# A change to a kernel

A Trainium2 kernel in Tile for eight cores. Each change is traced through the code before it is run; then its result is given, and at the end why.

## The inputs

From the reference program:

~~~python
D_MODEL = 1024
BATCH = 1
SEQ = 1024
DEPTH = 1
CHUNK = 64
PLE_DIM = 256
EPS = 1e-6
LRU_WIDTH = D_MODEL // 2
LRU_BLOCKS = 8
LRU_BLOCK = LRU_WIDTH // LRU_BLOCKS
CONV_WIDTH = 4
LRU_C = 8.0
N_Q_HEADS = 8
N_KV_HEADS = 2
HEAD_DIM = 64
Q_GROUP = N_Q_HEADS // N_KV_HEADS
WINDOW = 128
WINDOW_CHUNKS = WINDOW // CHUNK
ATTN_WIDTH = N_Q_HEADS * HEAD_DIM
KV_WIDTH = N_KV_HEADS * HEAD_DIM
MIX_WIDTH = LRU_WIDTH + ATTN_WIDTH
IN_WIDTH = 2 * LRU_WIDTH + ATTN_WIDTH + 2 * KV_WIDTH
D_FF = 4 * D_MODEL
NEG_INF = -1e30
kernel_name = "hymba_rglru_swa_sink_alibi_block"
_drawn_inputs = setup_float32
def setup_float32(seed: int = 0) -> dict:
    key = jax.random.key(0)
    ks = jax.random.split(key, 24)
    f32 = jnp.float32
    def nrm(k, shape, scale):
        return jax.random.normal(k, shape, f32) * scale
    def gain(k, shape):
        return 1.0 + 0.05 * jax.random.normal(k, shape, f32)
    a0 = jax.random.uniform(ks[10], (DEPTH, LRU_WIDTH), f32, 0.9, 0.999)
    base = a0 ** (1.0 / LRU_C)
    lam = jnp.log(base) - jnp.log1p(-base)
    return {
        "x": nrm(ks[0], (BATCH, SEQ, D_MODEL), 1.0),
        "p": nrm(ks[1], (DEPTH, BATCH, SEQ, PLE_DIM), 1.0),
        "g_mix": gain(ks[2], (DEPTH, D_MODEL)),
        "w_in": nrm(ks[3], (DEPTH, D_MODEL, IN_WIDTH), D_MODEL ** -0.5),
        "w_conv": nrm(ks[4], (DEPTH, CONV_WIDTH, LRU_WIDTH), CONV_WIDTH ** -0.5),
        "b_conv": nrm(ks[5], (DEPTH, LRU_WIDTH), 0.02),
        "w_lru_a": nrm(ks[6], (DEPTH, LRU_BLOCKS, LRU_BLOCK, LRU_BLOCK), LRU_BLOCK ** -0.5),
        "b_lru_a": nrm(ks[7], (DEPTH, LRU_WIDTH), 0.02),
        "w_lru_i": nrm(ks[8], (DEPTH, LRU_BLOCKS, LRU_BLOCK, LRU_BLOCK), LRU_BLOCK ** -0.5),
        "b_lru_i": nrm(ks[9], (DEPTH, LRU_WIDTH), 0.02),
        "lru_lambda": lam,
        "sinks": nrm(ks[11], (DEPTH, N_Q_HEADS), 0.5),
        "g_lru_out": gain(ks[12], (DEPTH, LRU_WIDTH)),
        "g_attn_out": gain(ks[13], (DEPTH, ATTN_WIDTH)),
        "w_out": nrm(ks[14], (DEPTH, MIX_WIDTH, D_MODEL), MIX_WIDTH ** -0.5),
        "g_ffn": gain(ks[15], (DEPTH, D_MODEL)),
        "w_ff1": nrm(ks[16], (DEPTH, D_MODEL, D_FF), D_MODEL ** -0.5),
        "w_ff2": nrm(ks[17], (DEPTH, D_FF, D_MODEL), D_FF ** -0.5),
        "g_ple": gain(ks[18], (DEPTH, D_MODEL)),
        "w_ple_gate": nrm(ks[19], (DEPTH, D_MODEL, D_MODEL), D_MODEL ** -0.5),
        "w_ple_proj": nrm(ks[20], (DEPTH, PLE_DIM, D_MODEL), PLE_DIM ** -0.5),
        "g_final": gain(ks[21], (D_MODEL,)),
    }
def setup_float32(seed=0):
    import zlib
    import numpy as np
    out = dict(_drawn_inputs(seed))
    spreads = {}
    factors = {'b_lru_a': 21.369, 'b_lru_i': 8.0, 'g_ple': 25.929}
    for name, (base, spread) in spreads.items():
        noise = np.random.default_rng([zlib.crc32(name.encode()), seed]).standard_normal(out[name].shape)
        drawn = base * np.exp(spread * noise) if base else spread * noise
        out[name] = __import__('jax').numpy.asarray(drawn.astype(out[name].dtype))
    for name, factor in factors.items():
        out[name] = (out[name] * factor).astype(out[name].dtype)
    return out
def setup_inputs():
    return {k: jnp.asarray(v).astype(jnp.bfloat16) for k, v in setup_float32(0).items()}
~~~

## The kernel

This version passes the check below.

~~~python
import numpy as np
import ml_dtypes
import concourse.bass as bass
from concourse import mybir
from concourse.libnrt import PhysicalAddress, get_dma_mask_from_physical, logical_to_physical_core_id
from concourse.masks import make_identity
F32 = mybir.dt.float32
BF = mybir.dt.bfloat16
ALU = mybir.AluOpType
ACT = mybir.ActivationFunctionType
AX = mybir.AxisListType
POOL = mybir.EngineType.Pool
GROUPS = [list(range(8))]
EPS = 1e-6
def input_shard_spec():
    return {
        "p": (None, None, ("core_a", "core_b", "hbm"), None),
        "w_ff1": (None, None, "hbm"),
        "w_ff2": (None, "hbm", None),
    }
def _bias_table():
    q = np.arange(64)[:, None]
    k = np.arange(128)[None, :]
    dist = np.abs(64 + q - k).astype(np.float32)
    slopes = 2.0 ** (-np.arange(1, 9, dtype=np.float32))
    b = -slopes[:, None, None] * dist[None]
    tab = np.zeros((8, 2, 64, 8, 128), np.float32)
    b = b.reshape(4, 2, 64, 128).transpose(1, 0, 2, 3).reshape(8, 64, 128)
    tab[:] = b.transpose(1, 0, 2)[None, None]
    tab[0, 0, :, :, :64] = -1e30
    return tab.reshape(8, 128, 1024).astype(ml_dtypes.bfloat16)
def _rank_table():
    t = np.zeros((8, 128, 16), np.float32)
    for r in range(8):
        t[r, :, 0] = 0.0 if r == 0 else 1.0
        if r:
            t[r, :, 1 + r - 1] = 1.0
    return t
def kernel(tc, ins, outs):
    nc = tc.nc
    out = outs[0]
    V, S, G, T = nc.vector, nc.scalar, nc.gpsimd, nc.tensor
    bias_d = nc.inline_tensor(_bias_table(), name="bias_tab")
    rank_d = nc.inline_tensor(_rank_table(), name="rank_tab")
    pid = nc.partition_id()
    HAND = {mybir.EngineType.PE, mybir.EngineType.Activation, mybir.EngineType.DVE}
    with tc.sbuf_pool(name="sb", bufs=1) as sb, tc.psum_pool(name="ps", bufs=8) as ps, \
            tc.sbuf_pool(name="rlp", bufs=2) as rlp, tc.manual_schedule(engines=HAND):
        def st(name, shape, dt=F32, tag=None):
            return sb.tile(shape, dt, name=name, tag=tag or name)
        def bank(name, dt=F32):
            n = 512 if dt == F32 else 1024
            return ps.tile([128, n], dt, name=name, tag="bank")
        def bc(v, n, m):
            return v.unsqueeze(2).to_broadcast([128, n, m])
        def v2(ap):
            return ap.rearrange("p (c t) -> p c t", c=2)
        def v4(ap):
            return ap.rearrange("p (c t) -> p c t", c=4)
        cg = st("cg", [64, 128])
        hxr = st("hxr", [128, 8, 128], BF)
        pxr = st("pxr", [128, 8, 128], BF)
        ev = [st("ev%d" % i, [128, 7, 256], BF) for i in range(4)]
        x_in = ins["x"][0]
        xo = st("xo", [128, 1024], BF)
        xh = st("xh", [64, 1024], BF)
        nc.sync.dma_start(out=xo[:], in_=x_in[bass.ds(pid * 128, 128), :])
        nc.sync.dma_start(out=xh[:], in_=x_in[bass.ds((pid + 7) % 8 * 128 + 64, 64), :])
        C = {}
        def consts(tile, eng, names):
            row = 0
            for nm, n in names:
                if nm == "w_conv":
                    s_ = ins[nm][0].rearrange("t (c p) -> (t c) p", p=128)
                else:
                    s_ = ins[nm][0].rearrange("(k p) -> k p", p=128)
                eng.dma_start(out=tile[row:row + n, :], in_=s_)
                C[nm] = (tile, row, n)
                row += n
            return row
        cA = st("cA", [32, 128], BF)
        nA = consts(cA, S, (("g_mix", 8), ("w_conv", 16), ("b_conv", 4)))
        cB = st("cB", [16, 128], BF)
        cC = st("cC", [24, 128], BF)
        ones = st("ones", [128, 128], BF)
        V.memset(ones[:], 1.0)
        identf = st("identf", [128, 128])
        identb = st("identb", [128, 128], BF)
        identz = st("identz", [128, 512], BF)
        make_identity(nc, identf[:])
        G.tensor_copy(identb[:], identf[:])
        G.tensor_copy(identz[:, 0:128], identf[:])
        nB = consts(cB, G, (("lru_lambda", 4),))
        brow = st("brow", [1, 2, 512], BF)
        G.dma_start(out=brow[:, 0, :], in_=ins["b_lru_a"][0:1, :])
        G.dma_start(out=brow[:, 1, :], in_=ins["b_lru_i"][0:1, :])
        S.activation(ev[3][:].rearrange("p r f -> p (r f)").rearrange("p (a f) -> p a f", f=128), ones[:].unsqueeze(1).to_broadcast([128, 14, 128]), ACT.Copy, scale=0.0)
        wga = st("wga", [128, 4, 64], BF)
        wgi = st("wgi", [128, 4, 64], BF)
        S.dma_start(out=wga[:], in_=ins["w_lru_a"][0].rearrange("(c h) i o -> (h i) c o", h=2))
        sink = st("sink", [128, 8], BF)
        biast = st("biast", [128, 1024], BF)
        rk = st("rk", [128, 16])
        w_in_d = ins["w_in"][0].rearrange("(k p) n -> p k n", p=128)
        w_lx = st("w_lx", [128, 8, 512], BF)
        w_q = st("w_q", [128, 8, 512], BF)
        w_kv = st("w_kv", [128, 8, 256], BF)
        w_lg = st("w_lg", [128, 8, 512], BF)
        nc.sync.dma_start(out=w_lx[:], in_=w_in_d[:, :, 0:512])
        nc.sync.dma_start(out=rk[:], in_=rank_d[bass.ds(pid, 1), :, :].rearrange("o p f -> (o p) f"))
        nc.sync.dma_start(out=wgi[:], in_=ins["w_lru_i"][0].rearrange("(c h) i o -> (h i) c o", h=2))
        nc.sync.dma_start(out=w_kv[:], in_=w_in_d[:, :, 1536:1792])
        nc.sync.dma_start(out=w_lg[:], in_=w_in_d[:, :, 512:1024])
        nc.sync.dma_start(out=w_q[:], in_=w_in_d[:, :, 1024:1536])
        nc.sync.dma_start(out=biast[:], in_=bias_d[bass.ds(pid, 1), :, :].rearrange("o p f -> (o p) f"))
        nc.sync.dma_start(out=sink[:], in_=ins["sinks"][0:1, :].to_broadcast([128, 8]))
        nC = consts(cC, nc.sync, (("g_lru_out", 4), ("g_attn_out", 4), ("g_ffn", 8), ("g_ple", 8)))
        p_in = st("p_in", [128, 256], BF)
        w_pp = st("w_pp", [128, 2, 1024], BF)
        nc.sync.dma_start(out=p_in[:], in_=ins["p"][0, 0])
        nc.sync.dma_start(out=w_pp[:], in_=ins["w_ple_proj"][0].rearrange("(k p) n -> p k n", p=128))
        wo_a = st("wo_a", [128, 4, 1024], BF)
        wo_l = st("wo_l", [128, 4, 1024], BF)
        wo_d = ins["w_out"][0].rearrange("(k p) n -> p k n", p=128)
        w1 = [st("w1_%d" % i, [128, 8, 512], BF) for i in range(4)]
        w1_d = ins["w_ff1"][0].rearrange("(k p) n -> p k n", p=128)
        mhalf = st("mhalf", [128, 1])
        V.memset(mhalf[:], -0.5)
        V.memset(identz[:, 128:512], 0.0)
        bda = st("bda", [128, 4, 128], BF)
        bdi = st("bdi", [128, 4, 128], BF)
        V.memset(bda[:], 0.0)
        V.memset(bdi[:], 0.0)
        onz = st("onz", [1, 512], BF)
        V.memset(onz[:, 128:512], 0.0)
        V.memset(onz[:, 0:128], 1.0)
        onesf = st("onesf", [128, 128])
        V.memset(onesf[:], 1.0)
        zer = st("zer", [128, 128])
        V.memset(zer[:], 0.0)
        for i in range(2):
            V.memset(ev[i][:], 0.0)
        G.memset(ev[2][:], 0.0)
        wrm = bank("wrm")
        def warm(n, rhs):
            for _ in range(n):
                T.matmul(wrm[:, 0:rhs.shape[-1]], identb[:], rhs, start=True, stop=True)
        warm(9, identz[:])
        junk = st("junk", [128, 1024], BF)
        junk2 = st("junk2", [128, 512], BF)
        ss0 = st("ss0", [128, 2])
        ssh = st("ssh", [64, 2])
        r0 = st("r0", [128, 1])
        rh = st("rh", [64, 1])
        hT = st("hT", [128, 8, 192], BF)
        xn = st("xn", [128, 1024], BF)
        xnh = st("xnh", [64, 1024], BF)
        CC = {}
        def cv(nm):
            t_, a, n = C[nm]
            return CC[id(t_)][:, a:a + n]
        def rnorm(xt, np_, ss, r_):
            S.activation(junk[0:np_, 0:512], xt[:, 0:512], ACT.Square, accum_out=ss[:, 0:1])
            V.scalar_tensor_tensor(junk2[0:np_, :], xt[:, 512:1024], 1.0, xt[:, 512:1024], ALU.mult, ALU.mult, accum_out=ss[:, 1:2])
            V.tensor_scalar(r_[:], ss[:, 0:1], ss[:, 1:2], 1024 * EPS, ALU.add, ALU.add)
            G.tensor_tensor(r_[:], r_[:], mhalf[0:np_, :], ALU.pow)
        rnorm(xo, 128, ss0, r0)
        rnorm(xh, 64, ssh, rh)
        V.tensor_scalar(xn[:], xo[:], r0[:], 32.0, ALU.mult, ALU.mult)
        cps = bank("cps", BF)
        T.transpose(cps[:, 0:nA], cA[0:nA, :], identb[0:nA, 0:nA])
        T.transpose(cps[:, 32:32 + nB], cB[0:nB, :], identb[0:nB, 0:nB])
        ccA = st("ccA", [128, 32])
        ccB = st("ccB", [128, 16])
        CC[id(cA)] = ccA
        CC[id(cB)] = ccB
        t0 = [bank("t0a", BF), bank("t0b", BF)]
        for k in range(8):
            T.transpose(t0[k // 4][:, 128 * (k % 4):128 * (k % 4) + 128], xn[:, 128 * k:128 * k + 128], identb[:])
        V.tensor_copy(ccA[:, 0:nA], cps[:, 0:nA])
        V.tensor_copy(ccB[:, 0:nB], cps[:, 32:32 + nB])
        V.tensor_scalar(xnh[:], xh[:], rh[:], 32.0, ALU.mult, ALU.mult)
        t1 = bank("t1", BF)
        for k in range(8):
            T.transpose(t1[:, 64 * k:64 * k + 64], xnh[:, 128 * k:128 * k + 128], identb[0:64, 0:64])
        gab = [bank("gab%d" % i) for i in range(2)]
        H = [slice(0, 2), slice(2, 4)]
        def gate(hh, w, c):
            return gab[hh][:, 256 * w + 128 * c:256 * w + 128 * c + 128]
        for hh in range(2):
            for w in range(2):
                for c in range(2):
                    c4 = 2 * hh + c
                    if w == 0 and c == 0:
                        T.matmul(gab[hh][:], brow[0:1, w, 128 * c4:128 * c4 + 128], onz[:], start=True, stop=False, skip_group_check=True)
                    else:
                        T.matmul(gate(hh, w, c), brow[0:1, w, 128 * c4:128 * c4 + 128], ones[0:1, :], start=False, stop=False, skip_group_check=True)
        warm(1, identz[:])
        gm = cv("g_mix")
        lam = cv("lru_lambda")
        la0 = st("la0", [128, 4])
        la1 = st("la1", [128, 4])
        la2 = st("la2", [128, 4])
        la3 = st("la3", [128, 4])
        c8h = st("c8h", [128, 4])
        dmy = st("dmy", [128, 1])
        epsb = st("epsb", [128, 1])
        diag = st("diag", [128, 16, 128], BF)
        def mkdiag(c, eng):
            for t in range(4):
                eng.tensor_scalar(diag[:, 4 * t + c, :], identb[:], cv("w_conv")[:, 4 * t + c:4 * t + c + 1], None, ALU.mult)
        mkdiag(2, G)
        mkdiag(3, G)
        V.tensor_tensor(hT[:, 0:4, 64:192], v4(t0[0][:, 0:512]), bc(gm[:, 0:4], 4, 128), ALU.mult)
        for k in range(4, 8):
            S.activation(hT[:, k, 64:192], t0[1][:, 128 * (k - 4):128 * (k - 4) + 128], ACT.Copy, scale=gm[:, k:k + 1])
        V.tensor_scalar(la0[:], lam, -1.0, None, ALU.mult)
        V.tensor_tensor(la0[:], la0[:], lam, ALU.min)
        V.tensor_tensor(hT[:, :, 0:64], t1[:, 0:512].rearrange("p (k t) -> p k t", k=8), bc(gm, 8, 64), ALU.mult)
        S.activation(la1[:], la0[:], ACT.Exp)
        S.activation(la3[:], la1[:], ACT.Ln, bias=onesf[:, 0:1])
        S.activation(dmy[:], onesf[:, 0:1], ACT.Tanh)
        m4 = st("m4", [128, 4])
        V.tensor_scalar(m4[:], lam, 0.0, 4.0, ALU.min, ALU.mult)
        mkdiag(0, V)
        V.tensor_scalar(la2[:], la1[:], 1.0, None, ALU.add)
        dgs = [(diag[:, 4 * t + 1, :], cv("w_conv")[:, 4 * t + 1:4 * t + 2]) for t in range(4)]
        V.tensor_scalar(dgs[0][0], identb[:], dgs[0][1], None, ALU.mult)
        V.tensor_scalar(la2[:], la2[:], -1.0, 1e-30, ALU.add, ALU.add)
        V.tensor_scalar(dgs[1][0], identb[:], dgs[1][1], None, ALU.mult)
        V.reciprocal(la2[:], la2[:])
        V.tensor_scalar(dgs[2][0], identb[:], dgs[2][1], None, ALU.mult)
        V.tensor_tensor(la2[:], la2[:], la1[:], ALU.mult)
        V.tensor_scalar(dgs[3][0], identb[:], dgs[3][1], None, ALU.mult)
        with tc.collective(replica_groups=GROUPS, shared_outs=[cg[:], hxr[:], pxr[:]] + [e[:] for e in ev], sems=7) as cc:
            s_cg, s_hx, s_px, s_o0, s_o1, s_o2, s_o3 = cc.sems
            s_out = [s_o0, s_o1, s_o2, s_o3]
            lxb = st("lxb", [128, 4, 131], BF)
            lxp = [bank("lxp0"), bank("lxp1")]
            for hh in range(2):
                for c in range(2):
                    for k in range(8):
                        T.matmul(lxp[hh][:, 131 * c:131 * c + 131], w_lx[:, k, 128 * (2 * hh + c):128 * (2 * hh + c) + 128], hT[:, k, 61:192], start=(k == 0), stop=(k == 7))
            def lx_out(hh):
                V.tensor_copy(lxb[:, H[hh], :], v2(lxp[hh][:, 0:262]))
                V.tensor_scalar(lxb[:, H[hh], 0:3], lxb[:, H[hh], 0:3], rk[:, 0:1], None, ALU.mult)
            kvb = bank("kvb")
            def vproj(c):
                for k in range(8):
                    T.matmul(kvb[:, 192 + 128 * c:320 + 128 * c], hT[:, k, 64 * c:64 * c + 128], w_kv[:, k, 128:256], start=(k == 0), stop=(k == 7))
            cvb = [bank("cvb0"), bank("cvb1")]
            lxc = st("lxc", [128, 4, 128], BF)
            def conv(hh):
                for c in range(2):
                    for t in range(4):
                        T.matmul(cvb[hh][:, 128 * c:128 * c + 128], diag[:, 4 * t + 2 * hh + c, :], lxb[:, 2 * hh + c, t:t + 128], start=(t == 0), stop=(t == 3))
            def conv_out(hh):
                V.tensor_tensor(lxc[:, H[hh], :], v2(cvb[hh][:, 0:256]), bc(cv("b_conv")[:, H[hh]], 2, 128), ALU.add)
            def mkbd(bd, wg):
                for h in range(2):
                    V.tensor_copy(bd[64 * h:64 * h + 64, :, 64 * h:64 * h + 64], wg[64 * h:64 * h + 64])
            lx_out(0)
            V.scalar_tensor_tensor(la3[:], la3[:], 1e-30, la2[:], ALU.add, ALU.mult)
            mkbd(bda, wga)
            conv(0)
            vproj(0)
            lx_out(1)
            conv(1)
            V.scalar_tensor_tensor(c8h[:], la3[:], -4.0, m4[:], ALU.mult, ALU.add)
            conv_out(0)
            mkbd(bdi, wgi)
            conv_out(1)
            qT = st("qT", [128, 4, 128], BF)
            for hh in range(2):
                for w, bd in enumerate((bda, bdi)):
                    for c in range(2):
                        T.matmul(gate(hh, w, c), bd[:, 2 * hh + c, :], lxc[:, 2 * hh + c, :], start=False, stop=True, skip_group_check=True)
            lgb = bank("lgb")
            for c in range(4):
                for k in range(8):
                    T.matmul(lgb[:, 128 * c:128 * c + 128], w_lg[:, k, 128 * c:128 * c + 128], hT[:, k, 64:192], start=(k == 0), stop=(k == 7))
            for k in range(8):
                T.matmul(kvb[:, 0:192], w_kv[:, k, 0:128], hT[:, k, :], start=(k == 0), stop=(k == 7))
            vproj(1)
            ta = st("ta", [128, 4, 128])
            ti = st("ti", [128, 4, 128])
            la = st("la", [128, 4, 128])
            aa = st("aa", [128, 4, 128])
            th = st("th", [128, 4, 128])
            q2 = st("q2", [128, 4, 128])
            w_a = st("w_a", [128, 4, 128])
            bt = st("bt", [128, 4, 128])
            hl = st("hl", [128, 4, 128])
            ac = st("ac", [128, 4, 128])
            ab = st("ab", [128, 2, 4])
            kT = st("kT", [128, 192], BF)
            kTs = st("kTs", [128, 192], BF)
            vv = st("vv", [128, 2, 128], BF)
            for hh in range(2):
                S.activation(ta[:, H[hh], :], v2(gab[hh][:, 0:256]), ACT.Tanh, scale=0.5)
                V.scalar_tensor_tensor(la[:, H[hh], :], ta[:, H[hh], :], 1.0, bc(c8h[:, H[hh]], 2, 128), ALU.add, ALU.mult)
                S.activation(ti[:, H[hh], :], v2(gab[hh][:, 256:512]), ACT.Tanh, scale=0.5)
                G.tensor_tensor(bt[:, H[hh], :], ti[:, H[hh], :], lxc[:, H[hh], :], ALU.mult)
                G.tensor_tensor(bt[:, H[hh], :], bt[:, H[hh], :], lxc[:, H[hh], :], ALU.add)
            qb = bank("qb")
            ksb = bank("ksb")
            def qproj(j):
                for k in range(8):
                    T.matmul(qb[:, 128 * j:128 * j + 128], w_q[:, k, 128 * j:128 + 128 * j], hT[:, k, 64:192], start=(k == 0), stop=(k == 7))
            for hh in range(2):
                S.activation(aa[:, H[hh], :], la[:, H[hh], :], ACT.Exp)
                S.activation(th[:, H[hh], :], la[:, H[hh], :], ACT.Tanh, scale=-1.0)
                V.tensor_tensor(q2[:, H[hh], :], aa[:, H[hh], :], aa[:, H[hh], :], ALU.mult)
            for hh in range(2):
                V.scalar_tensor_tensor(w_a[:, H[hh], :], q2[:, H[hh], :], 1.0, th[:, H[hh], :], ALU.add, ALU.mult)
            V.tensor_copy(kT[:], kvb[:, 0:192])
            qproj(0)
            qproj(1)
            for g in range(2):
                T.matmul(ksb[64 * g:64 * g + 64, 0:192], identb[:, 64 - 64 * g:128 - 64 * g], kT[:], start=True, stop=True, skip_group_check=True)
            qproj(2)
            qproj(3)
            ptp = bank("ptp", BF)
            pT2 = st("pT2", [128, 2, 128], BF)
            for k in range(2):
                T.transpose(ptp[:, 128 * k:128 * k + 128], p_in[:, 128 * k:128 * k + 128], identb[:])
            for c in range(2):
                V.tensor_tensor_scan(ac[:, c, :], aa[:, c, :], zer[:], 1.0, ALU.mult, ALU.add)
            for hh in range(2):
                S.activation(w_a[:, H[hh], :], w_a[:, H[hh], :], ACT.Sqrt, scale=0.25)
            lgh = st("lgh", [128, 512], tag="ta")
            u = st("u", [128, 512], tag="th")
            S.activation(u[:], lgb[:], ACT.Square, scale=0.21145921592589)
            S.activation(lgh[:], lgb[:], ACT.Copy, scale=0.5)
            G.tensor_tensor(u[:], u[:], lgh[:], ALU.mult)
            G.tensor_tensor(u[:], u[:], lgh[:], ALU.add)
            S.activation(kTs[:], ksb[:, 0:192], ACT.Copy)
            S.activation(vv[:], v2(kvb[:, 192:448]), ACT.Copy)
            S.activation(qT[:], v4(qb[:]), ACT.Copy, scale=0.125)
            S.activation(pT2[:], v2(ptp[:, 0:256]), ACT.Copy)
            S.activation(dmy[:], onesf[:, 0:1], ACT.Tanh)
            sk = [bank("sc0"), bank("sc1")]
            def scores(g):
                T.matmul(sk[g][:], identb[:], biast[:, 512 * g:512 * g + 512], start=True, stop=False, skip_group_check=True)
                for j in range(4):
                    kk = kT if j // 2 == g else kTs
                    for c in range(2):
                        T.matmul(sk[g][64 * c:64 * c + 64, 128 * j:128 * j + 128], qT[64 * g:64 * g + 64, j, 64 * c:64 * c + 64],
                                 kk[64 * g:64 * g + 64, 64 * c:64 * c + 128], start=False, stop=True, skip_group_check=True)
            for hh in range(2):
                V.tensor_tensor(bt[:, H[hh], :], bt[:, H[hh], :], w_a[:, H[hh], :], ALU.mult)
            for c in range(4):
                V.tensor_tensor_scan(hl[:, c, :], aa[:, c, :], bt[:, c, :], 0.0, ALU.mult, ALU.add)
            for c in range(2, 4):
                V.tensor_tensor_scan(ac[:, c, :], aa[:, c, :], zer[:], 1.0, ALU.mult, ALU.add)
            V.tensor_copy(ab[:, 1, :], hl[:, :, 127])
            V.tensor_scalar(ab[:, 0, :], ac[:, :, 127], rk[:, 0:1], None, ALU.mult)
            S.activation(u[:], u[:], ACT.Tanh, scale=1.5957691216057308)
            scores(0)
            abp = bank("abp")
            T.transpose(abp[0:8, 0:128], ab[:].rearrange("p a c -> p (a c)"), identf[:])
            scores(1)
            mx = st("mx", [128, 8])
            den = st("den", [128, 8])
            skf = st("skf", [128, 8])
            pr = st("pr", [128, 8, 128])
            prn = st("prn", [128, 8, 128], BF)
            sinkr = sink[:].rearrange("p (j r) -> p r j", r=2)
            GS = [slice(0, 4), slice(4, 8)]
            def rowmax(g):
                V.tensor_tensor(mx[:, GS[g]], mx[:, GS[g]], sinkr[:, g, :], ALU.max)
                V.tensor_tensor(skf[:, GS[g]], sinkr[:, g, :], mx[:, GS[g]], ALU.subtract)
                V.tensor_scalar(mx[:, GS[g]], mx[:, GS[g]], -1.0, None, ALU.mult)
            abT = st("abT", [8, 128])
            V.tensor_reduce(mx[:, GS[0]], v4(sk[0][:]), AX.X, ALU.max)
            V.tensor_copy(abT[:], abp[0:8, 0:128])
            rowmax(0)
            inc = cc.remote_dma_broadcast_einops(cg[:], abT[:], remote_sem=s_cg, repeat="R p f -> S (R p) f")
            cc.wait_inc(s_cg, inc, acquire=[cg[:]])
            for t_, d_ in [(wo_l, wo_d[:, 0:4, :]), (wo_a, wo_d[:, 4:8, :])] + [(w1[i], w1_d[:, :, 512 * i:512 * i + 512]) for i in range(2)]:
                G.tensor_copy(t_[0:1, 0, 0:1], abT[0:1, 0:1])
                nc.sync.dma_start(out=t_[:], in_=d_)
            t_g = st("t_g", [128, 512], tag="q2")
            G.tensor_tensor(t_g[:], u[:], lgh[:], ALU.mult)
            G.tensor_tensor(t_g[:], t_g[:], lgh[:], ALU.add)
            cgp = bank("cgp")
            T.matmul(cgp[:, 0:64], cg[:], identf[0:64, 0:64].rearrange("p (r x) -> p x r", r=8), start=True, stop=True)
            cps3 = bank("cps3", BF)
            T.transpose(cps3[:, 0:nC], cC[0:nC, :], identb[0:nC, 0:nC])
            ccC = st("ccC", [128, 24])
            CC[id(cC)] = ccC
            pp = st("pp", [128, 1024], BF)
            ch = st("ch", [128, 32])
            cb = st("cb", [128, 4, 8])
            ca = st("ca", [128, 32])
            hin = st("hin", [128, 4])
            hc = st("hc", [128, 4, 128], tag="w_a")
            yl = st("yl", [128, 4, 128], BF)
            sql = st("sql", [128, 4, 128], BF)
            def exps(g):
                for h in range(4 * g, 4 * g + 4):
                    S.activation(pr[:, h, :], sk[g][:, 128 * (h % 4):128 * (h % 4) + 128], ACT.Exp, bias=mx[:, h:h + 1], accum_out=den[:, h:h + 1])
                    if h == 4 * g:
                        S.activation(skf[:, GS[g]], skf[:, GS[g]], ACT.Exp)
            def hcar(c):
                V.scalar_tensor_tensor(hc[:, c, :], ac[:, c, :], hin[:, c:c + 1], hl[:, c, :], ALU.mult, ALU.add)
            m1, s1, n1 = mx[:, GS[1]], skf[:, GS[1]], sinkr[:, 1, :]
            V.tensor_reduce(m1, v4(sk[1][:]), AX.X, ALU.max)
            V.tensor_copy(ca[:], cgp[:, 0:32])
            V.tensor_tensor(m1, m1, n1, ALU.max)
            V.tensor_tensor_scan(ch[:], ca[:], cgp[:, 32:64], 0.0, ALU.mult, ALU.add)
            V.tensor_tensor(s1, n1, m1, ALU.subtract)
            V.tensor_tensor(cb[:], ch[:].rearrange("p (c r) -> p c r", c=4), rk[:, 1:9].unsqueeze(1).to_broadcast([128, 4, 8]), ALU.mult)
            V.tensor_scalar(m1, m1, -1.0, None, ALU.mult)
            V.tensor_reduce(hin[:], cb[:], AX.X, ALU.add)
            exps(0)
            exps(1)
            V.tensor_tensor(den[:, GS[0]], den[:, GS[0]], skf[:, GS[0]], ALU.add)
            hcar(0)
            V.reciprocal(den[:, GS[0]], den[:, GS[0]])
            for c in range(1, 4):
                hcar(c)
            V.tensor_tensor(yl[:], hc[:], v4(t_g[:]), ALU.mult)
            S.activation(sql[:], yl[:], ACT.Square)
            V.tensor_tensor(den[:, GS[1]], den[:, GS[1]], skf[:, GS[1]], ALU.add)
            V.tensor_tensor(prn[:, GS[0], :], pr[:, GS[0], :], bc(den[:, GS[0]], 4, 128), ALU.mult)
            V.tensor_copy(ccC[:, 0:nC], cps3[:, 0:nC])
            V.reciprocal(den[:, GS[1]], den[:, GS[1]])
            ptb = [bank("ptb0", BF), bank("ptb1", BF)]
            pT = st("pT", [128, 8, 128], BF)
            ob = bank("ob")
            ob3 = v4(ob[:])
            def ptrans(g):
                for h in range(4 * g, 4 * g + 4):
                    T.transpose(ptb[g][:, 128 * (h % 4):128 * (h % 4) + 128], prn[:, h, :], identb[:])
                S.activation(pT[:, GS[g], :], v4(ptb[g][:, 0:512]), ACT.Copy)
            def pv(g):
                for c in range(2):
                    for kv in range(2):
                        T.matmul(ob3[64 * g:64 * g + 64, 2 * kv:2 * kv + 2, 64 * c:64 * c + 64], vv[:, c, 64 * kv:64 * kv + 64],
                                 pT[:, 4 * g + 2 * kv:4 * g + 2 * kv + 2, 64 * c:64 * c + 64], start=True, stop=True, skip_group_check=True)
            x1p = [None] * 4
            def x1c(m):
                return x1p[m // 2][:, 128 * (m % 2):128 * (m % 2) + 128]
            nrm = {}
            nbs = bank("nbs")
            x1p[:] = [bank("x1p%d" % i) for i in range(4)]
            nbe = bank("nbe")
            def ms_sum(col, sq):
                for j in range(4):
                    T.matmul(nbs[:, col:col + 1], sq[:, j, :], ones[:, 0:1], start=(j == 0), stop=(j == 3))
                c_ = st("msc%d" % col, [128, 1])
                V.tensor_scalar(c_[:], nbs[:, col:col + 1], 1.0 / 512, EPS, ALU.mult, ALU.add)
                G.tensor_tensor(c_[:], c_[:], mhalf[:], ALU.pow)
                nrm[col] = c_
            def ms_bc(col):
                dg = st("msd%d" % col, [128, 128], tag="dg")
                V.tensor_scalar(dg[:], identf[:], nrm[col][:], None, ALU.mult)
                T.matmul(nbe[:, 128 * col:128 * col + 128], onesf[:], dg[:], start=True, stop=True)
                return nbe[:, 128 * col:128 * col + 128].unsqueeze(1).to_broadcast([128, 2, 128])
            for i in range(4):
                T.matmul(x1p[i][:, 0:256], xo[:, 256 * i:256 * i + 128], identz[:, 0:256], start=True, stop=False, skip_group_check=True)
            for m in range(1, 8, 2):
                T.matmul(x1c(m), xo[:, 128 * m:128 * m + 128], identb[:], start=False, stop=False, skip_group_check=True)
            for _ in range(4):
                T.matmul(nbe[:], identb[:], identz[:], start=True, stop=True)
            ms_sum(0, sql)
            ylg = st("ylg", [128, 4, 128], BF)
            G.tensor_tensor(ylg[:], yl[:], bc(cv("g_lru_out"), 4, 128), ALU.mult)
            V.tensor_tensor(prn[:, GS[1], :], pr[:, GS[1], :], bc(den[:, GS[1]], 4, 128), ALU.mult)
            ptrans(0)
            ptrans(1)
            s_l = ms_bc(0)
            pv(0)
            yln = st("yln", [128, 4, 128], BF)
            for hh in range(2):
                V.tensor_tensor(yln[:, H[hh], :], ylg[:, H[hh], :], s_l, ALU.mult)
            pv(1)
            sqa = st("sqa", [128, 4, 128], BF)
            yag = st("yag", [128, 4, 128], BF)
            yan = st("yan", [128, 4, 128], BF, tag="sql")
            S.activation(sqa[:], ob3, ACT.Square)
            def wol(k):
                for m in range(8):
                    T.matmul(x1c(m), wo_l[:, k, 128 * m:128 * m + 128], yln[:, k, :], start=False, stop=False, skip_group_check=True)
            wol(0)
            ms_sum(1, sqa)
            V.tensor_tensor(yag[:], ob3, bc(cv("g_attn_out"), 4, 128), ALU.mult)
            wol(1)
            wol(2)
            s_a = ms_bc(1)
            wol(3)
            ppb = [bank("ppb0"), bank("ppb1")]
            for hf in range(2):
                for k in range(2):
                    T.matmul(ppb[hf][:], pT2[:, k, :], w_pp[:, k, 512 * hf:512 * hf + 512], start=(k == 0), stop=(k == 1))
                S.activation(pp[:, 512 * hf:512 * hf + 512], ppb[hf][:], ACT.Copy, scale=0.5)
            for hh in range(2):
                V.tensor_tensor(yan[:, H[hh], :], yag[:, H[hh], :], s_a, ALU.mult)
            for k in range(4):
                for m in range(8):
                    T.matmul(x1c(m), wo_a[:, k, 128 * m:128 * m + 128], yan[:, k, :], start=False, stop=(k == 3), skip_group_check=True)
            w2 = [st("w2_%d" % i, [128, 16, 256], BF, tag=(None, None, "wo_l", "wo_a")[i]) for i in range(4)]
            w2_d = ins["w_ff2"][0].rearrange("(m p) n -> p m n", p=128)
            w_g = [st("w_g%d" % i, [128, 4, 1024], BF, tag=("w_lx", "w_lg")[i]) for i in range(2)]
            wg_d = ins["w_ple_gate"][0].rearrange("(k p) n -> p k n", p=128)
            h2 = st("h2", [128, 8, 128], BF)
            sq1 = st("sq1", [128, 8, 128], BF, tag="prn")
            x1T = st("x1T", [128, 8, 128])
            gf = cv("g_ffn")
            for i in range(4):
                if i % 2 == 0:
                    V.tensor_tensor(h2[:, 2 * i:2 * i + 2, :], v2(x1p[i][:, 0:256]), bc(gf[:, 2 * i:2 * i + 2], 2, 128), ALU.mult)
                else:
                    for m in range(2 * i, 2 * i + 2):
                        S.activation(h2[:, m, :], x1c(m), ACT.Copy, scale=gf[:, m:m + 1])
            def pair_send(dst, src, sem):
                for arm in tc.SwitchCoreId([POOL], n=128):
                    pa_ = PhysicalAddress.from_phys(arm.pa.phys ^ 1)
                    m = get_dma_mask_from_physical(arm.pa.phys, arm.pa.phys ^ 1)
                    cc.remote_dma(dst, src, remote_sem=sem, pid=pa_.pnc, routing_id=pa_.rid, dma_engine_mask=m)
                cc.wait_inc(sem, 16, acquire=[dst])
            pair_send(hxr[:], h2[:], s_hx)
            gfin = st("gfin", [128, 1024], BF)
            gfin_d = ins["g_final"].rearrange("(o n) -> o n", o=1)
            def late(t, dst, src, after=None):
                G.tensor_copy(t, h2[0:1, 7, 0:1] if after is None else after)
                nc.sync.dma_start(out=dst, in_=src)
            for i in range(2, 4):
                late(w1[i][0:1, 0, 0:1], w1[i][:], w1_d[:, :, 512 * i:512 * i + 512])
            for i in range(4):
                late(w2[i][0:1, 0, 0:1], w2[i][:], w2_d[:, :, 256 * i:256 * i + 256])
            late(w_g[0][0:1, 0, 0:1], w_g[0][:], wg_d[:, 0:4, :])
            for i in (1, 3, 0, 2):
                S.activation(sq1[:, 2 * i:2 * i + 2, :], v2(x1p[i][:, 0:256]), ACT.Square)
            for i in (0, 2, 1, 3):
                V.tensor_copy(x1T[:, 2 * i:2 * i + 2, :], v2(x1p[i][:, 0:256]))
            af = st("af", [128, 2, 16, 128], BF, tag="w_q")
            r2 = st("r2", [128, 128])
            def bc4(ap):
                return ap.unsqueeze(1).to_broadcast([128, 4, 128])
            def ff1(src, who, ms):
                for m4 in ms:
                    b = bank("f1")
                    for mm in range(4):
                        for k in range(8):
                            T.matmul(b[:, 128 * mm:128 * mm + 128], w1[m4][:, k, 128 * mm:128 * mm + 128], src[:, k, :], start=(k == 0), stop=(k == 7))
                    if who == 0 and m4 == 0:
                        rb = bank("rb")
                        for m in range(8):
                            T.matmul(rb[:, 0:128], ones[:], sq1[:, m, :], start=(m == 0), stop=(m == 7))
                        V.tensor_scalar(r2[:], rb[:, 0:128], 1.0 / 1024, EPS, ALU.mult, ALU.add)
                        V.reciprocal(r2[:], r2[:])
                    rl = rlp.tile([128, 4, 128], BF, name="rl")
                    S.activation(rl[:], v4(b[:]), ACT.Relu)
                    dst = af[:, who, 4 * m4:4 * m4 + 4, :]
                    if who:
                        V.tensor_tensor(dst, rl[:], rl[:], ALU.mult)
                    else:
                        rq = rlp.tile([128, 4, 128], F32, name="rq")
                        V.tensor_tensor(rq[:], rl[:], rl[:], ALU.mult)
                        V.tensor_tensor(dst, rq[:], bc4(r2[:]), ALU.mult)
            ff1(h2, 0, (0, 1))
            ff1(hxr, 1, (0, 1, 2, 3))
            ff1(h2, 0, (2, 3))
            def ff2c(dst, m, who):
                for k in range(16):
                    T.matmul(dst, w2[m // 2][:, k, 128 * (m % 2):128 * (m % 2) + 128], af[:, who, k, :], start=(k == 0), stop=(k == 15))
            px = st("px", [128, 8, 128], BF, tag="q2")
            for hf in range(2):
                b = bank("fp")
                for mm in range(4):
                    ff2c(b[:, 128 * mm:128 * mm + 128], 4 * hf + mm, 1)
                S.activation(px[:, 4 * hf:4 * hf + 4, :], v4(b[:]), ACT.Copy)
            pair_send(pxr[:], px[:], s_px)
            late(w_g[1][0:1, 0, 0:1], w_g[1][:], wg_d[:, 4:8, :], px[0:1, 7, 0:1])
            late(gfin[0:1, 0:1], gfin[:], gfin_d.to_broadcast([128, 1024]), px[0:1, 7, 0:1])
            S.activation(dmy[:], r2[:, 0:1], ACT.Tanh)
            base = st("base", [128, 8, 128], tag="pr")
            for hf in range(2):
                sl = slice(4 * hf, 4 * hf + 4)
                V.tensor_tensor(base[:, sl, :], pxr[:, sl, :], bc4(r2[:]), ALU.mult)
                V.tensor_tensor(base[:, sl, :], base[:, sl, :], x1T[:, sl, :], ALU.add)
            x2b = st("x2b", [128, 8, 128], BF, tag="la")
            h3 = st("h3", [128, 8, 128], BF, tag="bt")
            sq3 = st("sq3", [128, 8, 128], BF, tag="aa")
            gp = cv("g_ple")
            gt = st("gt", [128, 1024], BF, tag="diag")
            x3 = st("x3", [128, 1024], BF, tag="x1T")
            u2 = st("u2", [128, 1024], BF, tag="w_pp")
            r3 = st("r3", [128, 1])
            t3 = [bank("t3a", BF), bank("t3b", BF)]
            b3 = bank("s3b")
            def post(m):
                T.matmul(b3[:, 0:1], sq3[:, m, :], ones[:, 0:1], start=(m == 0), stop=(m == 7))
                T.transpose(t3[m // 4][:, 128 * (m % 4):128 * (m % 4) + 128], x2b[:, m, :], identb[:])
            for m in range(8):
                b = bank("fo_")
                ff2c(b[:, 0:128], m, 0)
                V.tensor_tensor(x2b[:, m, :], b[:, 0:128], base[:, m, :], ALU.add)
                V.tensor_scalar(h3[:, m, :], x2b[:, m, :], gp[:, m:m + 1], None, ALU.mult)
                S.activation(sq3[:, m, :], x2b[:, m, :], ACT.Square)
                for j in ((), (), (), (), (0,), (1, 2), (3,), (4, 5))[m]:
                    post(j)
                if m == 6:
                    V.tensor_tensor(u2[:, 0:512], t3[0][:, 0:512], pp[:, 0:512], ALU.add)
            CS = [slice(0, 320), slice(320, 640), slice(640, 896), slice(896, 1024)]
            gbk = []
            for qq in range(4):
                b = bank("gb")
                n = CS[qq].stop - CS[qq].start
                for k in range(8):
                    if qq == 0 and k == 7:
                        post(6)
                        post(7)
                        V.tensor_scalar(r3[:], b3[:, 0:1], 1024 * EPS, 1.0 / 256, ALU.add, ALU.mult)
                        G.tensor_tensor(r3[:], r3[:], mhalf[:], ALU.pow)
                        V.tensor_tensor(u2[:, 512:1024], t3[1][:, 0:512], pp[:, 512:1024], ALU.add)
                    T.matmul(b[:, 0:n], h3[:, k, :], w_g[k // 4][:, k % 4, CS[qq]], start=(k == 0), stop=(k == 7))
                gbk.append(b[:, 0:n])
            fo = st("fo", [128, 1024], BF, tag="xn")
            x3g = st("x3g", [128, 1024], BF, tag="hl")
            s4 = st("s4", [128, 4])
            r4 = st("r4", [128, 1])
            r4p = st("r4p", [128, 1])
            def tanh_(qq):
                S.activation(gt[:, CS[qq]], gbk[qq], ACT.Tanh, scale=r3[:])
            def mix(qq):
                sl = CS[qq]
                V.tensor_tensor(gt[:, sl], gt[:, sl], pp[:, sl], ALU.mult)
                V.tensor_tensor(x3[:, sl], gt[:, sl], u2[:, sl], ALU.add)
            def ssq(qq, eng):
                if eng is S:
                    S.activation(junk[:, CS[qq]], x3[:, CS[qq]], ACT.Square, accum_out=s4[:, qq:qq + 1])
                else:
                    V.scalar_tensor_tensor(junk2[:, CS[qq].start - 512:CS[qq].stop - 512], x3[:, CS[qq]], 1.0, x3[:, CS[qq]], ALU.mult, ALU.mult, accum_out=s4[:, qq:qq + 1])
            def gmul(sl):
                V.tensor_tensor(x3g[:, sl], x3[:, sl], gfin[:, sl], ALU.mult)
            tanh_(0)
            mix(0)
            tanh_(1)
            ssq(0, S)
            gmul(CS[0])
            mix(1)
            tanh_(2)
            gmul(CS[1])
            mix(2)
            tanh_(3)
            ssq(1, S)
            ssq(2, V)
            mix(3)
            gmul(CS[2])
            ssq(3, V)
            V.tensor_scalar(r4p[:], s4[:, 0:1], s4[:, 1:2], 1024 * EPS, ALU.add, ALU.add)
            V.tensor_tensor(r4p[:], r4p[:], s4[:, 2:3], ALU.add)
            V.tensor_scalar(r4[:], s4[:, 3:4], r4p[:], 1.0 / 1024, ALU.add, ALU.mult)
            G.tensor_tensor(r4[:], r4[:], mhalf[:], ALU.pow)
            gmul(CS[3])
            def fin(eng, i):
                sl = slice(256 * i, 256 * i + 256)
                if eng is S:
                    S.activation(fo[:, sl], x3g[:, sl], ACT.Copy, scale=r4[:])
                else:
                    V.tensor_scalar(fo[:, sl], x3g[:, sl], r4[:], None, ALU.mult)
            fin(S, 0)
            fin(V, 2)
            fin(V, 1)
            fin(V, 3)
            out3 = out[0].rearrange("(r p) n -> p r n", p=128)
            order = (2, 0, 1, 3)
            for arm in tc.SwitchCoreId([POOL], n=256):
                lg = arm.logical % 8
                root = logical_to_physical_core_id(arm.logical - lg, arm.node_id_4 if hasattr(arm, "node_id_4") else 0, trn_type="TRN2")
                for qq in order:
                    if lg:
                        to = PhysicalAddress.from_phys(root)
                        m = get_dma_mask_from_physical(arm.pa.phys, root)
                        eng = [e for e in range(16) if m >> e & 1][:8]
                        m = sum(1 << e for e in eng)
                        cc.remote_dma(ev[qq][:, lg - 1, :], fo[:, 256 * qq:256 * qq + 256], remote_sem=s_out[qq], pid=to.pnc, routing_id=to.rid, dma_engine_mask=m)
                    else:
                        cc.wait_inc(s_out[qq], 56, acquire=[ev[qq][:]])
            nc.sync.dma_start(out=out3[:, 0, :], in_=fo[:])
            for qq in order:
                nc.sync.dma_start(out=out3[:, 1:8, 256 * qq:256 * qq + 256], in_=ev[qq][:])
~~~

## The check

Each version is built for the chip and then run in the instruction-level simulator with its race detector on. The run must end, and the outputs must be finite and agree with the reference within bounds. A version can fail by a data race, a semaphore race, a deadlock, NaN or inf, wrong values, a read of memory that it has not written, or a refusal by the build. The simulator fills memory that was never written with NaN and refuses most reads of bytes that still belong to an earlier tile. Tile gives a tile its slot at its first write; tiles of one tag take their slots in the order in which the code first writes them, while other ready work may be reordered; a deadlock over slots is found when the kernel is built.

## Change 1, to the kernel above

~~~diff
--- before.py
+++ after.py
@@ -181,6 +181,7 @@
         V.tensor_copy(ccB[:, 0:nB], cps[:, 32:32 + nB])
         V.tensor_scalar(xnh[:], xh[:], rh[:], 32.0, ALU.mult, ALU.mult)
         t1 = bank("t1", BF)
+        warm(1, identz[:, 0:384])
         for k in range(8):
             T.transpose(t1[:, 64 * k:64 * k + 64], xnh[:, 128 * k:128 * k + 128], identb[0:64, 0:64])
         gab = [bank("gab%d" % i) for i in range(2)]
@@ -195,7 +196,6 @@
                         T.matmul(gab[hh][:], brow[0:1, w, 128 * c4:128 * c4 + 128], onz[:], start=True, stop=False, skip_group_check=True)
                     else:
                         T.matmul(gate(hh, w, c), brow[0:1, w, 128 * c4:128 * c4 + 128], ones[0:1, :], start=False, stop=False, skip_group_check=True)
-        warm(1, identz[:])
         gm = cv("g_mix")
         lam = cv("lru_lambda")
         la0 = st("la0", [128, 4])
@@ -281,7 +281,6 @@
                     T.matmul(lgb[:, 128 * c:128 * c + 128], w_lg[:, k, 128 * c:128 * c + 128], hT[:, k, 64:192], start=(k == 0), stop=(k == 7))
             for k in range(8):
                 T.matmul(kvb[:, 0:192], w_kv[:, k, 0:128], hT[:, k, :], start=(k == 0), stop=(k == 7))
-            vproj(1)
             ta = st("ta", [128, 4, 128])
             ti = st("ti", [128, 4, 128])
             la = st("la", [128, 4, 128])
@@ -313,6 +312,7 @@
                 V.tensor_tensor(q2[:, H[hh], :], aa[:, H[hh], :], aa[:, H[hh], :], ALU.mult)
             for hh in range(2):
                 V.scalar_tensor_tensor(w_a[:, H[hh], :], q2[:, H[hh], :], 1.0, th[:, H[hh], :], ALU.add, ALU.mult)
+            V.tensor_tensor_scan(ac[:, 0, :], aa[:, 0, :], zer[:], 1.0, ALU.mult, ALU.add)
             V.tensor_copy(kT[:], kvb[:, 0:192])
             qproj(0)
             qproj(1)
@@ -324,7 +324,7 @@
             pT2 = st("pT2", [128, 2, 128], BF)
             for k in range(2):
                 T.transpose(ptp[:, 128 * k:128 * k + 128], p_in[:, 128 * k:128 * k + 128], identb[:])
-            for c in range(2):
+            for c in range(1, 2):
                 V.tensor_tensor_scan(ac[:, c, :], aa[:, c, :], zer[:], 1.0, ALU.mult, ALU.add)
             for hh in range(2):
                 S.activation(w_a[:, H[hh], :], w_a[:, H[hh], :], ACT.Sqrt, scale=0.25)
@@ -335,10 +335,9 @@
             G.tensor_tensor(u[:], u[:], lgh[:], ALU.mult)
             G.tensor_tensor(u[:], u[:], lgh[:], ALU.add)
             S.activation(kTs[:], ksb[:, 0:192], ACT.Copy)
-            S.activation(vv[:], v2(kvb[:, 192:448]), ACT.Copy)
             S.activation(qT[:], v4(qb[:]), ACT.Copy, scale=0.125)
-            S.activation(pT2[:], v2(ptp[:, 0:256]), ACT.Copy)
             S.activation(dmy[:], onesf[:, 0:1], ACT.Tanh)
+            vproj(1)
             sk = [bank("sc0"), bank("sc1")]
             def scores(g):
                 T.matmul(sk[g][:], identb[:], biast[:, 512 * g:512 * g + 512], start=True, stop=False, skip_group_check=True)
@@ -356,6 +355,7 @@
             V.tensor_copy(ab[:, 1, :], hl[:, :, 127])
             V.tensor_scalar(ab[:, 0, :], ac[:, :, 127], rk[:, 0:1], None, ALU.mult)
             S.activation(u[:], u[:], ACT.Tanh, scale=1.5957691216057308)
+            S.activation(pT2[:], v2(ptp[:, 0:256]), ACT.Copy)
             scores(0)
             abp = bank("abp")
             T.transpose(abp[0:8, 0:128], ab[:].rearrange("p a c -> p (a c)"), identf[:])
@@ -390,6 +390,10 @@
             ccC = st("ccC", [128, 24])
             CC[id(cC)] = ccC
             pp = st("pp", [128, 1024], BF)
+            ppb = [bank("ppb0"), bank("ppb1")]
+            for hf in range(2):
+                for k in range(2):
+                    T.matmul(ppb[hf][:], pT2[:, k, :], w_pp[:, k, 512 * hf:512 * hf + 512], start=(k == 0), stop=(k == 1))
             ch = st("ch", [128, 32])
             cb = st("cb", [128, 4, 8])
             ca = st("ca", [128, 32])
@@ -413,8 +417,10 @@
             V.tensor_tensor(cb[:], ch[:].rearrange("p (c r) -> p c r", c=4), rk[:, 1:9].unsqueeze(1).to_broadcast([128, 4, 8]), ALU.mult)
             V.tensor_scalar(m1, m1, -1.0, None, ALU.mult)
             V.tensor_reduce(hin[:], cb[:], AX.X, ALU.add)
+            V.tensor_copy(ccC[:, 0:nC], cps3[:, 0:nC])
             exps(0)
             exps(1)
+            S.activation(pp[:, 0:512], ppb[0][:], ACT.Copy, scale=0.5)
             V.tensor_tensor(den[:, GS[0]], den[:, GS[0]], skf[:, GS[0]], ALU.add)
             hcar(0)
             V.reciprocal(den[:, GS[0]], den[:, GS[0]])
@@ -422,9 +428,10 @@
                 hcar(c)
             V.tensor_tensor(yl[:], hc[:], v4(t_g[:]), ALU.mult)
             S.activation(sql[:], yl[:], ACT.Square)
+            S.activation(pp[:, 512:1024], ppb[1][:], ACT.Copy, scale=0.5)
+            S.activation(vv[:], v2(kvb[:, 192:448]), ACT.Copy)
             V.tensor_tensor(den[:, GS[1]], den[:, GS[1]], skf[:, GS[1]], ALU.add)
             V.tensor_tensor(prn[:, GS[0], :], pr[:, GS[0], :], bc(den[:, GS[0]], 4, 128), ALU.mult)
-            V.tensor_copy(ccC[:, 0:nC], cps3[:, 0:nC])
             V.reciprocal(den[:, GS[1]], den[:, GS[1]])
             ptb = [bank("ptb0", BF), bank("ptb1", BF)]
             pT = st("pT", [128, 8, 128], BF)
@@ -458,17 +465,26 @@
                 V.tensor_scalar(dg[:], identf[:], nrm[col][:], None, ALU.mult)
                 T.matmul(nbe[:, 128 * col:128 * col + 128], onesf[:], dg[:], start=True, stop=True)
                 return nbe[:, 128 * col:128 * col + 128].unsqueeze(1).to_broadcast([128, 2, 128])
-            for i in range(4):
+            def x1fill(i):
                 T.matmul(x1p[i][:, 0:256], xo[:, 256 * i:256 * i + 128], identz[:, 0:256], start=True, stop=False, skip_group_check=True)
-            for m in range(1, 8, 2):
+                m = 2 * i + 1
                 T.matmul(x1c(m), xo[:, 128 * m:128 * m + 128], identb[:], start=False, stop=False, skip_group_check=True)
+            x1fill(0)
+            x1fill(1)
             for _ in range(4):
                 T.matmul(nbe[:], identb[:], identz[:], start=True, stop=True)
             ms_sum(0, sql)
+            V.tensor_tensor(prn[:, GS[1], :], pr[:, GS[1], :], bc(den[:, GS[1]], 4, 128), ALU.mult)
             ylg = st("ylg", [128, 4, 128], BF)
-            G.tensor_tensor(ylg[:], yl[:], bc(cv("g_lru_out"), 4, 128), ALU.mult)
-            V.tensor_tensor(prn[:, GS[1], :], pr[:, GS[1], :], bc(den[:, GS[1]], 4, 128), ALU.mult)
+            def ylgc(c):
+                S.activation(ylg[:, c, :], yl[:, c, :], ACT.Copy, scale=cv("g_lru_out")[:, c:c + 1])
+            ylgc(0)
+            ylgc(1)
             ptrans(0)
+            x1fill(2)
+            x1fill(3)
+            ylgc(2)
+            ylgc(3)
             ptrans(1)
             s_l = ms_bc(0)
             pv(0)
@@ -488,13 +504,8 @@
             V.tensor_tensor(yag[:], ob3, bc(cv("g_attn_out"), 4, 128), ALU.mult)
             wol(1)
             wol(2)
+            wol(3)
             s_a = ms_bc(1)
-            wol(3)
-            ppb = [bank("ppb0"), bank("ppb1")]
-            for hf in range(2):
-                for k in range(2):
-                    T.matmul(ppb[hf][:], pT2[:, k, :], w_pp[:, k, 512 * hf:512 * hf + 512], start=(k == 0), stop=(k == 1))
-                S.activation(pp[:, 512 * hf:512 * hf + 512], ppb[hf][:], ACT.Copy, scale=0.5)
             for hh in range(2):
                 V.tensor_tensor(yan[:, H[hh], :], yag[:, H[hh], :], s_a, ALU.mult)
             for k in range(4):
~~~

### Trace

1. The hunks in order.
 - `warm(1, identz[:, 0:384])` is added before the `t1` transposes, and `warm(1, identz[:])` after the gate seeds is removed: bank `wrm`.
 - `vproj(1)` moves from after the `kvb[:, 0:192]` group to after `S.activation(dmy...)`: bank `kvb`, columns 320:448.
 - The `ac[:, 0, :]` scan moves before the `kT` copy, and the remaining loop becomes `range(1, 2)`.
 - The `vv` copy moves to after `sql`. The `pT2` copy moves to after the `u` Tanh.
 - `ppb0`/`ppb1` and their matmuls move to after the `cps3` transpose. The two `pp` copies go after `exps(1)` and after `sql`.
 - The `ccC` copy moves before `exps(0)`.
 - The `x1p` fills are split into `x1fill(i)`, and two of them come after `ptrans(0)`.
 - `ylg` goes from one G multiply to four S copies with a scale. `prn` for group 1 moves up.
 - `wol(3)` goes ahead of `ms_bc(1)`.

2. Warm-up. `wrm[:, 0:rhs.shape[-1]]` becomes 384 fp32 columns, 1536 bytes, inside one 2 KiB bank. `identz[:, 0:128]` is written by `G.tensor_copy` and `identz[:, 128:512]` by `V.memset`, both earlier. At this point `wrm`, `cps`, `t0a`, `t0b` are live, so `t1` finds a slot. `wrm` is now released earlier than before. No value depends on it.

3. Does the later `vproj(1)` damage `kvb`? The writes in order are `vproj(0)` (192:320), the K group (0:192), then `vproj(1)` (320:448), each with `start=(k == 0)`. The Trainium skill's PSUM page says a first matmul clears only the bits over the bank, not the data, and that the harm falls on a group still open. The first two groups have had `stop` at k=7 before the third starts, so 0:320 keep their data. Columns 320:448 accumulate over eight matmuls with no other start in that bank between them. `V.tensor_copy(kT[:], kvb[:, 0:192])` is traced before `vproj(1)`, and Tile orders that V read before the T write. The operands `hT` and `w_kv` have tags of their own, so nothing has replaced them.

4. `vv` is now written after `sql`. Its first readers are in `pv(0)`, far below, and `pv(1)`. The copy reads 192:448, all written by then. Who writes `vv` under that name: only this line, before `pv`. Closed.

5. Scans: `ac[:, 0]` reads `aa[:, 0]`, filled by the hh=0 Exp above it. c=1 follows in the one-trip loop, and c=2,3 in `for c in range(2, 4)`. All four are there before `ab[:, 0, :]` reads `ac[:, :, 127]`.

6. Does the longer life of `kvb` starve the eight slots? First writes in order, with live counts:
 - `lxp0`, `lxp1`, `cvb0`, `kvb`, `cvb1`: with `gab0`, `gab1`, well under eight, since `lx_out` and `conv_out` empty them.
 - `lgb`, `qb`, `ksb`, `ptp`: live are `kvb`, `lgb`, `qb`, `ksb`, `ptp`, five in all; `gab` was read by the Tanh lines before.
 - `sc0`, `abp`, `sc1`: `lgb`, `ksb`, `qb`, `ptp` have had their last reads in code, so live are `kvb`, `sc0`, `abp`, `sc1`, four.
 - `cgp`, `cps3`, `ppb0`, `ppb1`: `abp` was read by `abT`; live are `kvb`, `sc0`, `sc1`, `cgp`, `cps3`, `ppb0`, `ppb1`, seven.
 
 Seven of eight is enough.

7. Could slots go round in strict turn instead? Counting from zero, `kvb` is tile 10 and `sc1` tile 18, so under strict rotation `sc1` would wait for the `vv` copy, which stands behind `exps(1)` on S, which reads `sc1`: a cycle. The earlier version tests this rule: there `x1p0` is tile 21 and `ob` tile 29, with `x1p0` live past `ob`, and it builds. So slots come from whatever is free, as Tile's pool does, and step 6's count holds.

8. Slots after that. Before `x1fill(0)` the code has read `cgp`, `sc0`, `sc1`, `cps3`, `ppb0`, `ppb1` and `kvb` for the last time. First writes then go `x1p0`, `x1p1`, `nbe`, `nbs`, `ptb0`, `x1p2`, `x1p3`, `ptb1`, `ob`. At `x1p3` seven are live at most, counting `ptb0`; its copy to `pT` is already in code inside `ptrans(0)`. `ptb1` makes at most eight. At `ob`, both `ptb` have their copies: four `x1p`, `nbe`, `nbs`, `ob` make seven. The old later `ppb` pair is gone.

9. `pT2` and `ppb`. `ptp` is written by two transposes; the S copy after the `u` Tanh precedes the `ppb` matmuls in code, so T waits for it. `w_pp` was loaded at the start, and its successor by tag, `u2`, is written much later. Each `ppb` group is 512 fp32, exactly one bank. `pp[:, 0:512]` and `pp[:, 512:1024]` are both written before `u2` and `mix` read them.

10. `ccC` against `ylgc`. `ccC[:, 0:nC]` is copied from `cps3` on V before `exps(0)`. `ylgc(c)` reads `cv("g_lru_out")[:, c:c + 1]`, a [128,1] fp32 column in SBUF, as an activation scale; the ScalarE page allows a per-partition scale operand. Its input `yl` is written by V before. Trips c=0..3 cover all of `ylg`, and `yln` reads it afterwards.

11. Can the reordered queues wait in a ring? V's `ccC` waits on T's `cps3`, which follows `cgp`, which needs the `cg` receive and hence `abT`, earlier on V. S's `exps(0)` waits on `mx` from V above. S's `pp` copies wait on T's `ppb`, which need only `pT2`, earlier on S. T's `ptrans(0)` needs `prn` group 0, earlier on V. T's `ms_bc(0)` needs `dg`, which needs G's `pow`, which needs the `nbs` sum, earlier on T. Each edge points back in the code, so no ring forms.

12. `x1fill(i)`. For i=0, the first matmul gives `xo` block 0 in columns 0:128 and zeros in 128:256, with bits set; then m=1 adds block 1 into 128:256 of `x1p[0]`. For i=3, block 6, then m=7 into `x1p[3]`. All four run before `wol(0)`. Each bank gets a single `start=True`.

13. `wol(3)` before `ms_bc(1)` only changes the T order over different banks; `yln[:, 3]` is ready from hh=1. The moved `prn` line needs the `den` reciprocal of group 1, which stands above.

14. Weighing: no step leaves a fault. The riskiest access is the long hold of `kvb` until the `vv` copy, with `ppb0` and `ppb1` opened beneath it; the count of seven live banks out of eight closes it. The forecast is that the version builds, ends and agrees with the reference.

Verdict before the run: it passes the check (chance of passing: 92 in 100).

### Result

The version passed the check.

## Why change 1 passed

A near version read memory that it had not written, or went out of bounds:

~~~text
concourse.bass_interp.WorkerFailure: Worker process crashed during simulation: 1 (exit code 1), 2 (exit code 1), 3 (exit code 1), 4 (exit code 1), 5 (exit code 1), 6 (exit code 1), 7 (exit code 1), 8 (exit code 1)
Worker 1 raised RuntimeError: Attempt to read data for psum tensor ppb0_587 (id: 22) accessed memory that's potentially conflicting with
- wrm_194 (line 53, id: 1)
- cvb0_340 (line 53, id: 11)
- ptp_499 (line 53, 
~~~

From that version to this one:

~~~diff
--- before.py
+++ after.py
@@ -392,4 +392,7 @@
             pp = st("pp", [128, 1024], BF)
             ppb = [bank("ppb0"), bank("ppb1")]
+            for hf in range(2):
+                for k in range(2):
+                    T.matmul(ppb[hf][:], pT2[:, k, :], w_pp[:, k, 512 * hf:512 * hf + 512], start=(k == 0), stop=(k == 1))
             ch = st("ch", [128, 32])
             cb = st("cb", [128, 4, 8])
@@ -469,7 +472,4 @@
             x1fill(0)
             x1fill(1)
-            for hf in range(2):
-                for k in range(2):
-                    T.matmul(ppb[hf][:], pT2[:, k, :], w_pp[:, k, 512 * hf:512 * hf + 512], start=(k == 0), stop=(k == 1))
             for _ in range(4):
                 T.matmul(nbe[:], identb[:], identz[:], start=True, stop=True)
~~~

It holds because each `ppb` bank is filled before it is copied out. The place that could most easily break is `S.activation(pp[:, 0:512], ppb[0][:], ACT.Copy, scale=0.5)`, now placed right after `exps(1)`, with the second copy after `sql`. The loop that issues the four `T.matmul(ppb[hf][:], ...)` matmuls stands above both, directly after the `bank` calls. Tile traces dependencies in code order, so each copy waits for its bank's `stop=(k == 1)` matmul.

The near version has the same `bank` calls and copies, but its matmuls come after `x1fill(1)`, below both copies. Code order then gives the copies no earlier writer to wait for. The message fits: a read of `ppb0` met memory "potentially conflicting with" `wrm`, `cvb0` and `ptp`, earlier tiles of the shared `bank` tag. The printed part of the message names no instruction, but the first `pp` copy is the only line in the code that reads `ppb0`. The rule comes from the stated check and the message: most reads of bytes that still belong to an earlier tile are refused, and this one was. The chip was not run.

In the kernel before the change, each `pp` copy followed its matmuls inside one loop.

The trace in hindsight. Step 11 comes closest to the deciding fact: "S's `pp` copies wait on T's `ppb`", with step 1 giving both positions. No step states outright that the matmuls must stand above the copies, and step 14 names the `kvb` hold as riskiest, although the near version broke at `ppb0`.

Step 11 is false at "which need only `pT2`": those matmuls also read `w_pp` and write two bank slots. `w_pp` is loaded early, so no ring follows. The counts in steps 6 to 8 recount correctly: seven live at `ppb1`, at most eight at `ptb1`, seven at `ob`. The pass settles the build doubt over slots in steps 6 to 8.

To carry over. When a change moves matmuls and the PSUM copies that drain them to separate places, check for each bank that the filling lines still precede the first read in code order, before counting slots.
